# A change to a kernel

A Trainium2 kernel in raw Bass. Each change is traced through the code before it is run; then its result is given, and at the end why.

## The inputs

From the reference program:

~~~python
D_MODEL = 1024
BATCH = 1
SEQ = 256
DEPTH = 1
RET_HEADS = 8
RET_HEAD_DIM = 64
RET_WIDTH = RET_HEADS * RET_HEAD_DIM
RET_CHUNK = 128
MLA_HEADS = 8
MLA_NOPE_DIM = 64
MLA_ROPE_DIM = 32
MLA_V_DIM = 64
MLA_Q_RANK = 256
MLA_KV_RANK = 128
MLA_WIDTH = MLA_HEADS * MLA_V_DIM
MIX_WIDTH = RET_WIDTH + MLA_WIDTH
IN_WIDTH = 4 * RET_WIDTH + MLA_Q_RANK + MLA_KV_RANK + MLA_ROPE_DIM
D_FF = 2816
CONV_WIDTH = 3
Q_BLOCK = 128
ROPE_BASE = 10000.0
EPS = 1e-6
DEPTH_2 = 2
GRID_W = 64
CTX_LEN = 256
LN_EPS = 1e-5
HEAD_DIM = 64
N_HEADS_A = D_MODEL // (2 * HEAD_DIM)
V_DIM = 2 * HEAD_DIM
QK_W = N_HEADS_A * 2 * HEAD_DIM
V_W = N_HEADS_A * V_DIM
ATTN_OUT = V_W
ATTN_SCALE = HEAD_DIM ** -0.5
ROPE_AXIS_PAIRS = HEAD_DIM // 4
CHUNK = 128
SGU_GROUPS = 4
SGU_W = D_MODEL // 2
SGU_GC = SGU_W // SGU_GROUPS
AB_IN = 2 * QK_W + V_W + 2 * SGU_W
AB_OUT = ATTN_OUT + SGU_W
AB_SPLITS = [QK_W, 2 * QK_W, 2 * QK_W + V_W, 2 * QK_W + V_W + SGU_W]
POOL_WINDOWS = (2, 4, 8, 16)
P_HEADS = 8
def setup_inputs(seed=0):
    out = dict(first_inputs(seed))
    for name, value in second_inputs(seed + 1).items():
        if name != "x":
            out[name + "_2"] = value
    return out
def setup_inputs(seed=0):
    import zlib
    import numpy as np
    out = dict(_drawn_inputs(seed))
    spreads = {}
    factors = {'ret_gn_w': 21.324,
     'mla_q_norm_w': 8.0,
     'mla_kv_norm_w': 7.782,
     'ffn_norm_w': 3.328,
     'conv_b': 14.672,
     'ada_b_2': 2.952,
     'diff_lam_2': 5.43,
     'diff_norm_g_2': 21.4,
     'sgu_ln_g_2': 23.136,
     'sgu_ln_b_2': 47.829,
     'sgu_b_2': 7.76,
     'pool_scale_2': 4.804}
    for name, (base, spread) in spreads.items():
        noise = np.random.default_rng([zlib.crc32(name.encode()), seed]).standard_normal(out[name].shape)
        drawn = base * np.exp(spread * noise) if base else spread * noise
        out[name] = __import__('jax').numpy.asarray(drawn.astype(out[name].dtype))
    for name, factor in factors.items():
        out[name] = (out[name] * factor).astype(out[name].dtype)
    return out
~~~

## The kernel

This version passes the check below. Parts that the changes do not touch are left out, as marked.

~~~python
from contextlib import ExitStack
import math
import numpy as np
import concourse.bass as bass
from concourse import mybir
F32 = mybir.dt.float32
U32 = mybir.dt.uint32
I32 = mybir.dt.int32
ALU = mybir.AluOpType
ACT = mybir.ActivationFunctionType
AX = mybir.AxisListType.X
SLOTS = 8
ASLOTS = 4
NEG = -3.0e38
EPS = 1e-6
LN_EPS = 1e-5
ALPHA = 4.0 ** 0.25
LAM_INIT = 0.8 - 0.6 * math.exp(0.0)
TWO_PI = 2.0 * math.pi
C1 = 6.28125
C2 = float(np.float32(np.floor((TWO_PI - C1) * 2.0 ** 20) / 2.0 ** 20))
C3 = float(np.float32(TWO_PI - C1 - C2))
MAGIC = 12582912.0
COLS = {}
def _cols():
    at = 0
    for name, n in (("attn", 8), ("gn", 4), ("qn", 2), ("kvn", 1), ("ffn", 8), ("cw", 132), ("cb", 44),
                    ("dng", 1), ("sgb", 4), ("ps", 8), ("c", 8), ("cc", 8)):
        COLS[name] = at
        at += n
    return at
NCOLS = _cols()
def build(nc, A, out):
    ctx = ExitStack()
    def sb(name, shape, dt=F32):
        return ctx.enter_context(nc.sbuf_tensor(name, shape, dt))
    def sem(name):
        return ctx.enter_context(nc.semaphore(name))
# ... lines 39 to 43 left out
    def bump(s, k):
        keys[id(s)] = s
        count[id(s)] = count.get(id(s), 0) + k
        return (id(s), count[id(s)])
    def flat(toks):
        for t in toks:
            if t is None:
                continue
            if isinstance(t, list):
                yield from flat(t)
            else:
                yield t
    eng = {"pe": nc.tensor, "act": nc.scalar, "dve": nc.vector, "pool": nc.gpsimd, "sp": nc.sync}
    def push(e, fn, after, s=None, k=1):
        for sid, v in flat(after):
            if seen[e].get(sid, 0) < v:
                seen[e][sid] = v
                eng[e].wait_ge(keys[sid], v)
        ins = fn(eng[e])
        if s is None:
            return None
        ins.then_inc(s, k)
        return bump(s, k)
    def last(e):
        n = count.get(id(own[e]), 0)
        return (id(own[e]), n) if n else None
    def V(fn, *after):
        return push("dve", fn, [*after, last("dve")], own["dve"])
    def V0(fn, *after):
        return push("dve", fn, after, own["dve"])
    def G0(fn, *after):
        return push("pool", fn, after, own["pool"])
    def S0(fn, *after):
        return push("act", fn, after, own["act"])
    def S(fn, *after):
        return push("act", fn, [*after, last("act")], own["act"])
    def G(fn, *after):
        return push("pool", fn, [*after, last("pool")], own["pool"])
    def T(fn, *after):
        return push("pe", fn, after)
    def TS(fn, *after):
        return push("pe", fn, after, own["pe"])
    def D(e, o, i, s, *after):
        return push(e, lambda q: q.dma_start(o, i), after, s, 16)
    big = sb("big", [128, 32768])
    ring = sb("ring", [128, SLOTS, 1024])
    hT = sb("hT", [128, 8, 256])
    xr = sb("xr", [128, 2, 1024])
# ... lines 92 to 98 left out
    RT = sb("RT", [128, 3, 256])
# ... lines 100 to 103 left out
    ps = [ctx.enter_context(nc.psum_tensor(f"ps{i}", [128, 512], F32)) for i in range(8)]
    pfree = [None] * 8
    s_slot = [sem(f"s_slot{i}") for i in range(SLOTS)]
    s_aslot = [sem(f"s_aslot{i}") for i in range(ASLOTS)]
    s_ld = [sem(f"s_ld{i}") for i in range(12)]
    s_out = sem("s_out")
    smat = [0]
    def small(n):
        a = smat[0]
        assert a + n <= 512
        smat[0] += n
        return sm[:, a:a + n]
    def small_reset(at=0):
        smat[0] = at
# ... lines 118 to 128 left out
    def peer_src(l):
        r = [A["peer_wq"][l, n] for n in range(16)]
        r += [A["peer_k"][l, n] for n in range(2)]
        r += [A["peer_u"][l, n] for n in range(128)]
        r += [A["peer_v"][l, n] for n in range(128)]
        return r
# ... lines 135 to 141 left out
    def load(n, *after):
        if n < len(src):
            w = src[n].shape[1]
            tile_tok[n] = D("sp", ring[:, n % SLOTS, 0:w], src[n], s_slot[n % SLOTS], *after)
    def take():
        n = nxt[0]
        nxt[0] += 1
        return n, ring[:, n % SLOTS, :], tile_tok[n]
    def release(n, tok):
        load(n + SLOTS, tok)
    t_cols = D("act", cols[:, :], A["cols"], s_ld[0])
    t_x = D("sp", xr[:, :, :], A["x"].rearrange("(t p) d -> p t d", p=128), s_ld[1])
    t_xT = D("sp", hT[:, :, :], A["xT"].rearrange("(k p) t -> p k t", p=128), s_ld[2])
    for n in range(SLOTS):
        load(n)
    def const(n, shape):
        assert shape[0] == 128
        v = n
        return v
    B = {}
    off = [0]
    def region(n):
        a = off[0]
        off[0] += n
        assert off[0] <= 32768, off[0]
        return big[:, a:a + n]
    zi = [G(lambda q: q.memset(ident[:, :], 0.0)), G(lambda q: q.memset(ones[:, :], 1.0))]
# ... lines 169 to 172 left out
    t_eps = [V(lambda q, i=i, v=v: q.memset(eps1[:, i:i + 1], v)) for i, v in
             enumerate((EPS, LN_EPS, math.pi / 2, 0.0))]
    def tmm(o, i, *after):
        return TS(lambda q: q.transpose(o, i, ident[0:i.shape[0], 0:i.shape[0]]), *after)
    def mm(o, l, r, start, stop, sig, *after):
        f = lambda q: q.matmul(o, l, r, start=start, stop=stop)
        return TS(f, *after) if sig else T(f, *after)
# ... lines 180 to 187 left out
    SMKEEP = smat[0]
    atasks = []
    for l in range(2):
        for qn in range(6):
# ... lines 192 to 194 left out
    def aload(n, *after):
        if n < len(atiles):
            l, qn, k = atiles[n]
            atok[n] = D("pool", aring[:, n % ASLOTS, :],
                        A["ada_w"][l, k * 128:(k + 1) * 128, qn * 1024:(qn + 1) * 1024], s_aslot[n % ASLOTS],
                        *after)
    abtok = {}
    s_ab = [sem(f"s_ab{i}") for i in range(4)]
    def abload(i, *after):
        if i < len(atasks):
            l, qn = atasks[i]
            abtok[i] = D("pool", abr[0:1, i % 4, :], A["ada_b"][l:l + 1, qn * 1024:(qn + 1) * 1024],
                         s_ab[i % 4], t_ab, *after)
    for n in range(ASLOTS):
        aload(n)
    for i in range(4):
        abload(i)
    acc_free = [None, None]
    t_ada = {}
    astate = [0, 0]
    def ada_task(bank):
        i = astate[0]
        if i >= len(atasks):
            return
        astate[0] += 1
        l, qn = atasks[i]
        both = l == 0 and qn < 2
        prev = [None, None]
        for k in range(8):
            n = i * 8 + k
            for z in ((0, 1) if both else (0,)):
                a = acc[:, z, :]
                sc = sc_[:, 8 * z + k:8 * z + k + 1]
                w = aring[:, n % ASLOTS, :]
                prior = abr[:, i % 4, :] if k == 0 else a
                prev[z] = V(lambda q, a=a, sc=sc, w=w, prior=prior: q.scalar_tensor_tensor(
                    out=a, in0=w, scalar=sc, in1=prior, op0=ALU.mult, op1=ALU.add),
                    atok[n], t_sc, prev[z], abtok[i] if k == 0 else None, acc_free[z] if k == 0 else None)
            last = prev[1] if both else prev[0]
            aload(n + ASLOTS, last)
            if k == 0:
                abload(i + 4, last)
        if qn in (2, 5):
            r = 32 * (2 * l + (qn == 5))
            for n in range(2):
                t = mm(ps[bank][:, :], ones[:, :], acc[:, 0, n * 512:(n + 1) * 512], True, True, True,
                       prev[0], zi, pfree[bank])
                pfree[bank] = S(lambda q, r=r, n=n: q.activation(gr[r:r + 1, n * 512:(n + 1) * 512],
                                                                 ps[bank][r:r + 1, :], ACT.Copy), t)
                acc_free[0] = t
            t_ada[(l, qn)] = pfree[bank]
        else:
            for z in ((0, 1) if both else (0,)):
                for m in range(8):
                    t = mm(ps[bank][:, m:m + 1], acc[:, z, m * 128:(m + 1) * 128], ones[:, 0:1], True, True,
                           m == 7, prev[z], zi, pfree[bank])
                acc_free[z] = t
                dst = adx[:, qn, :] if z else adc[:, l, {0: 0, 1: 1, 3: 2, 4: 3}[qn], :]
                add = 1.0 if qn in (1, 4) else 0.0
                pfree[bank] = V(lambda q, dst=dst, add=add: q.tensor_scalar(dst, ps[bank][:, 0:8], add, None,
                                                                            ALU.add), t)
                t_ada[(l, qn, z)] = pfree[bank]
# ... lines 257 to 276 left out
    def rms_rstd(x2, n, eps_i, *after):
        o = small(len(x2))
        ss = small(len(x2))
        ta = []
        for i, (x, junk) in enumerate(x2):
            ta.append(S(lambda q, i=i, x=x, junk=junk: q.activation(junk, x, ACT.Square,
                                                                    accum_out=ss[:, i:i + 1]), *after))
        t = V(lambda q: q.tensor_scalar(ss, ss, 1.0 / n, (EPS, LN_EPS)[eps_i], ALU.mult, ALU.add), ta)
        t = S(lambda q: q.activation(ss, ss, ACT.Sqrt), t)
        t = V(lambda q: q.reciprocal(o, ss), t)
        return o, t
    def proj(nchunk, per, width, lhs, banks, evac, ready, extra=None):
        for c in range(nchunk):
            w = width(c)
            bb = banks[c % len(banks)]
            ls = [lhs] + ([extra[0]] if extra and c in extra[1] else [])
            fin = {}
            for p_ in range(per):
                n, sl, tk = take()
                for ks in range(2):
                    k = 2 * p_ + ks
                    for z, L in enumerate(ls):
                        for tb in range(2):
                            lastk = k == 2 * per - 1
                            lastt = ks == 1 and z == len(ls) - 1 and tb == 1
                            b = bb[2 * z + tb]
                            t = mm(ps[b][:, 0:w], L[:, k, tb * 128:(tb + 1) * 128], sl[:, ks * 512:ks * 512 + w],
                                   k == 0, lastk, lastk or lastt, tk, ready, pfree[b] if k == 0 else None)
                            if lastk:
                                fin[(z, tb)] = t
                            if lastt:
                                release(n, t)
            for (z, tb), t in fin.items():
                pfree[bb[2 * z + tb]] = evac(c, z, tb, ps[bb[2 * z + tb]][:, 0:w], t)
    def bc(ap, shape):
        return ap.to_broadcast(shape)
# ... lines 313 to 321 left out
    rmask = region(8 * 384).rearrange("p (h n) -> p h n", h=8)
    amask = region(384)
    sT = region(2 * 384).rearrange("p (a n) -> p a n", a=2)
# ... lines 325 to 329 left out
    t_rm = D("act", rmask, A["rmask"], s_ld[5])
# ... lines 331 to 343 left out
    for cc in (C1, C2, C3):
        t = V(lambda q, cc=cc: q.scalar_tensor_tensor(out=ang, in0=kk_, scalar=-cc, in1=ang, op0=ALU.mult,
                                                      op1=ALU.add), t)
    t = V(lambda q: q.tensor_scalar(ang, ang, 3.1415925, -3.1415925, ALU.min, ALU.max), t)
    ts = S(lambda q: q.activation(cs[:, 1, :, :], ang, ACT.Sin), t)
    t = V(lambda q: q.scalar_tensor_tensor(out=kk_, in0=ang, scalar=-1.0, in1=ang, op0=ALU.mult, op1=ALU.max), t)
    tc = S(lambda q: q.activation(cs[:, 0, :, :], kk_, ACT.Sin, scale=-1.0, bias=eps1[:, 2:3]), t, t_eps)
    t_cs = [ts, tc]
    t_P = {}
    def evA(c, z, tb, p, t):
        w = p.shape[1]
        e = S(lambda q: q.activation(P5[:, tb, c * 512:c * 512 + w], p, ACT.Copy, scale=rs1[:, tb:tb + 1]),
              t, t_rs1)
        t_P[(c, tb)] = e
        if tb == 1:
            ada_task(7)
        return e
    proj(5, 4, lambda c: 512 if c < 4 else 416, hT, [(0, 1), (2, 3)], evA, t_h)
    def rope(dst, xin, heads, half, cosA, sinA, scr, after, vec=V, stride=None):
        cb = bc(cosA.unsqueeze(1), [128, heads, half])
        sbb = bc(sinA.unsqueeze(1), [128, heads, half])
        n = heads * half
        t1, t2, t3, t4 = (s[:, 0:n].rearrange("p (h f) -> p h f", f=half) for s in scr)
        x1, x2 = xin[:, :, 0:half], xin[:, :, half:2 * half]
        a = vec(lambda q: q.tensor_tensor(t1, x1, cb, ALU.mult), *after)
        b = vec(lambda q: q.tensor_tensor(t2, x2, sbb, ALU.mult), *after)
        c = vec(lambda q: q.tensor_tensor(t3, x1, sbb, ALU.mult), *after)
        d = vec(lambda q: q.tensor_tensor(t4, x2, cb, ALU.mult), *after)
        e = vec(lambda q: q.tensor_tensor(dst[:, :, 0:half], t1, t2, ALU.subtract), a, b, c, d)
        f = vec(lambda q: q.tensor_tensor(dst[:, :, half:2 * half], t3, t4, ALU.add), c, d, a, b)
        return [e, f]
# ... lines 375 to 377 left out
    for tb in range(2):
# ... lines 379 to 395 left out
    mv = region(2 * 512).rearrange("p (t n) -> p t n", t=2)
# ... lines 397 to 400 left out
    for (lo, hi, bb) in ((0, 480, (0, 1)), (480, 768, (2, 3))):
        for tb in range(2):
# ... lines 403 to 413 left out
    t_mk = {}
    for c in range(2):
        for tb in range(2):
# ... lines 417 to 433 left out
    for tb in range(2):
# ... lines 435 to 438 left out
        kr = rope(kpe[:, 0:1, :], kin, 1, 16, c2, s2, [s[:, 0:16] for s in (tmpR[:, 3, 0:16], tmpR[:, 3, 16:32],
                  tmpR[:, 3, 32:48], tmpR[:, 3, 48:64])], (t_P[(4, tb)], t_cs, lastm[0]))
        t_mkr[tb] = V(lambda q, tb=tb: q.tensor_copy(mk[:, tb, :, 64:96], bc(kpe[:, 0:1, :], [128, 8, 32])),
                      kr, t_mk[(0, tb)], t_mk[(1, tb)])
        lastm[0] = [t_mqr[tb], t_mkr[tb]]
    t_qkT = transpose_in([[qk[:, tb, k * 128:(k + 1) * 128] for tb in range(2)] for k in range(8)],
                         lambda k: qkT[:, k, :], [2, 3],
                         lambda k, d, p, t: S(lambda q: q.activation(d, p, ACT.Copy), t),
                         lambda k, tb: t_qk[tb])
    sfree = [None, None]
    roT = {0: None, 1: None}
    for h in range(8):
        b = 4 + h % 2
        r = 64 * (h % 2)
        qh, kh = qkT[r:r + 64, h // 2, :], qkT[r:r + 64, 4 + h // 2, :]
        mm(ps[b][:, 0:256], kh[:, 0:128], qh, True, True, False, t_qkT, pfree[b])
        t = mm(ps[b][:, 256:384], kh[:, 128:256], qh[:, 128:256], True, True, True)
        e = V(lambda q, b=b, h=h: q.tensor_tensor(sT[:, h % 2, :], ps[b][:, 0:384], rmask[:, h, :], ALU.mult),
              t, t_rm, sfree[h % 2])
        pfree[b] = e
        v = [P5[:, tb, 1024 + h * 64:1088 + h * 64] for tb in range(2)]
        fr = [pfree[0], pfree[1]] if h == 0 else None
        mm(ps[0][:, h * 64:h * 64 + 64], sT[:, h % 2, 0:128], v[0], True, True, False, e, fr, t_P[(2, 0)],
           t_P[(2, 1)])
        mm(ps[1][:, h * 64:h * 64 + 64], sT[:, h % 2, 128:256], v[0], True, False, False)
        t = mm(ps[1][:, h * 64:h * 64 + 64], sT[:, h % 2, 256:384], v[1], False, True, True)
        sfree[h % 2] = t
    t_mix = {}
    mu, vr = small(16), small(16)
    for tb in range(2):
        t_ro = S(lambda q, tb=tb: q.activation(ro[:, tb, :], ps[tb][:, :], ACT.Copy), t)
        pfree[tb] = t_ro
        v = ro[:, tb, :].rearrange("p (h d) -> p h d", d=64)
        v2 = ro2[:, tb, :].rearrange("p (h d) -> p h d", d=64)
        m, w = mu[:, tb * 8:tb * 8 + 8], vr[:, tb * 8:tb * 8 + 8]
        a = V(lambda q: q.tensor_reduce(m, v, AX, ALU.add), t_ro)
        a = V(lambda q: q.tensor_scalar(m, m, 1.0 / 64, None, ALU.mult), a)
        a = V(lambda q: q.tensor_tensor(v, v, bc(m.unsqueeze(2), [128, 8, 64]), ALU.subtract), a)
        b_ = S(lambda q, tb=tb: q.activation(ro2[:, tb, :], ro[:, tb, :], ACT.Square), a)
        b_ = V(lambda q: q.tensor_reduce(w, v2, AX, ALU.add), b_)
        b_ = V(lambda q: q.tensor_scalar(w, w, 1.0 / 64, EPS, ALU.mult, ALU.add), b_)
        b_ = S(lambda q: q.activation(w, w, ACT.Sqrt), b_)
# ... lines 481 to 487 left out
    t_mqT = transpose_in([[mq[:, tb, h, :] for tb in range(2)] for h in range(8)], lambda h: mqT[:, h, :], [2, 3],
                         lambda k, d, p, t: S(lambda q: q.activation(d, p, ACT.Copy), t, t_qkT),
                         lambda k, tb: [t_mqr[tb], t_mq[(0, tb)]])
    t_mkT = transpose_in([[mk[:, tb, h, :] for tb in range(2)] for h in range(8)], lambda h: mkT[:, h, :], [4, 5],
                         lambda k, d, p, t: V(lambda q: q.tensor_copy(d, p), t, t_mix[("r", 0)], t_mix[("r", 1)],
                                              sfree[0], sfree[1], t_qk[0]),
                         lambda k, tb: t_mkr[tb])
    msc = (64 + 32) ** -0.5
    esb = Bb[:, :, :, :].rearrange("p a b n -> p (a b n)")[:, 0:768].rearrange("p (a n) -> p a n", a=2)
    pT = sT
    assert off[0] <= 32768 - 10240
    mx = small(16).rearrange("p (h t) -> p h t", t=2)
    rsu = small(16).rearrange("p (h t) -> p h t", t=2)
    efree, ptfree = [None, None], [sfree[0], sfree[1]]
    for h in range(8):
        b = 2 + h % 2
        i2 = h % 2
        mm(ps[b][:, 0:128], mqT[:, h, 0:128], mkT[:, h, 0:128], True, True, False, t_mqT, t_mkT, pfree[b])
        t = mm(ps[b][:, 128:384], mqT[:, h, 128:256], mkT[:, h, :], True, True, True)
        e = V(lambda q, b=b, i2=i2: q.scalar_tensor_tensor(out=esb[:, i2, :], in0=ps[b][:, 0:384], scalar=msc,
                                                           in1=amask, op0=ALU.mult, op1=ALU.add),
              t, t_am, efree[i2])
        pfree[b] = e
        m0 = V(lambda q, i2=i2, h=h: q.tensor_reduce(mx[:, h, 0:1], esb[:, i2, 0:128], AX, ALU.max, negate=True), e)
        m1 = V(lambda q, i2=i2, h=h: q.tensor_reduce(mx[:, h, 1:2], esb[:, i2, 128:384], AX, ALU.max, negate=True), e)
        x0 = S(lambda q, i2=i2, h=h: q.activation(esb[:, i2, 0:128], esb[:, i2, 0:128], ACT.Exp,
                                                  bias=mx[:, h, 0:1], accum_out=rsu[:, h, 0:1]), m0, m1)
        x1 = S(lambda q, i2=i2, h=h: q.activation(esb[:, i2, 128:384], esb[:, i2, 128:384], ACT.Exp,
                                                  bias=mx[:, h, 1:2], accum_out=rsu[:, h, 1:2]), m0, m1)
        b2 = 4 + h % 2
        for j in range(3):
            t = tmm(ps[b2][:, j * 128:(j + 1) * 128], esb[:, i2, j * 128:(j + 1) * 128], x0, x1, pfree[b2])
        efree[i2] = t
        e = S(lambda q, b2=b2, i2=i2: q.activation(pT[:, i2, :], ps[b2][:, 0:384], ACT.Copy), t, ptfree[i2])
        pfree[b2] = e
        fr = [pfree[0], pfree[1]] if h == 0 else None
        c = slice(h * 64, h * 64 + 64)
        mm(ps[0][:, c], pT[:, i2, 0:128], mv[:, 0, c], True, True, False, e, fr, list(t_mk.values()))
        mm(ps[1][:, c], pT[:, i2, 128:256], mv[:, 0, c], True, False, False)
        t = mm(ps[1][:, c], pT[:, i2, 256:384], mv[:, 1, c], False, True, True)
        ptfree[i2] = t
    a = V(lambda q: q.reciprocal(rsu.rearrange("p h t -> p (h t)"), rsu.rearrange("p h t -> p (h t)")), x0, x1)
    for tb in range(2):
        o = mixed[:, tb, 512:1024].rearrange("p (h d) -> p h d", d=64)
        pv = ps[tb][:, :].rearrange("p (h d) -> p h d", d=64)
        pfree[tb] = V(lambda q, tb=tb, o=o, pv=pv: q.tensor_tensor(
            o, pv, bc(rsu[:, :, tb:tb + 1], [128, 8, 64]), ALU.mult), a, t)
        t_mix[("m", tb)] = pfree[tb]
    mixT = qkT
    t_mT = transpose_in([[mixed[:, tb, k * 128:(k + 1) * 128] for tb in range(2)] for k in range(8)],
                        lambda k: mixT[:, k, :], [2, 3],
                        lambda k, d, p, t: (S(lambda q: q.activation(d, p, ACT.Copy, scale=wcol("gn", k)), t)
                                            if k < 4 else V(lambda q: q.tensor_copy(d, p), t)),
                        lambda k, tb: t_mix[("r" if k < 4 else "m", tb)])
    t_x1 = {}
    def evO(c, z, tb, p, t):
        e = V(lambda q: q.tensor_tensor(xr[:, tb, c * 512:(c + 1) * 512], xr[:, tb, c * 512:(c + 1) * 512], p,
                                        ALU.add), t, t_x)
        t_x1[(c, tb)] = e
        return e
    proj(2, 4, lambda c: 512, mixT, [(0, 1), (4, 5)], evO, t_mT)
    small_reset(SMKEEP)
    all_x1 = list(t_x1.values())
    rs4, t_rs4 = rms_rstd([(xr[:, tb, :], junk) for tb in range(2)], 1024, 0, all_x1)
    off[0] = 0
    hn = region(2048).rearrange("p (t n) -> p t n", t=2)
# ... lines 554 to 570 left out
    for f in range(22):
# ... lines 572 to 580 left out
        i2 = f % 2
        es, fr = [], []
# ... lines 583 to 588 left out
        for half in range(2):
# ... lines 590 to 592 left out
            for j in (1, 2):
                e = V(lambda q: q.scalar_tensor_tensor(out=o[:, j:256], in0=p[:, 0:256 - j],
                                                       scalar=wcol("cw", (2 - j) * 44 + ff), in1=o[:, j:256],
                                                       op0=ALU.mult, op1=ALU.add), fr)
            es.append(e)
        pfree[b] = es
        s_ = S(lambda q, i2=i2: q.activation(sg[:, i2, :], cv[:, i2, 0:256], ACT.Silu), es[0], sfree2[i2])
        e = V(lambda q, i2=i2, f=f: q.tensor_tensor(aT[:, f, :], sg[:, i2, :], cv[:, i2, 256:512], ALU.mult),
              s_, es[1])
        cfree[i2] = [e]
        sfree2[i2] = e
        t_aT.append(e)
        if f % 3 == 1:
            ada_task(7)
    while astate[0] < len(atasks):
        ada_task(7)
    for k in range(22):
        n, sl, tk = take()
        for tb in range(2):
            for c in range(2):
                b = 2 * tb + c
                t = mm(ps[b][:, :], aT[:, k, tb * 128:(tb + 1) * 128], sl[:, c * 512:(c + 1) * 512], k == 0, k == 21,
                       tb + c == 2, tk, t_aT[k], pfree[b] if k == 0 else None)
        release(n, t)
    tx = []
    for tb in range(2):
        for c in range(2):
            b = 2 * tb + c
            pfree[b] = V(lambda q, tb=tb, c=c, b=b: q.tensor_tensor(
                xr[:, tb, c * 512:(c + 1) * 512], xr[:, tb, c * 512:(c + 1) * 512], ps[b][:, :], ALU.add), t)
            tx.append(pfree[b])
    small_reset(SMKEEP)
# ... lines 625 to 628 left out
    def modulated(l, which, ready, banks=(4, 5)):
        shc, scc = adc[:, l, 2 * which, :], adc[:, l, 2 * which + 1, :]
        ta = [t_ada[(l, 3 * which, 0)], t_ada[(l, 3 * which + 1, 0)]]
        def ev(k, d, p, t):
            if k // 2 % 2:
                return S(lambda q: q.activation(d, p, ACT.Identity, scale=scc[:, k:k + 1], bias=shc[:, k:k + 1]),
                         t, ta)
            return V(lambda q: q.tensor_scalar(d, p, scc[:, k:k + 1], shc[:, k:k + 1], ALU.mult, ALU.add), t, ta)
        return transpose_in([[xr[:, tb, k * 128:(k + 1) * 128] for tb in range(2)] for k in range(8)],
                            lambda k: hT[:, k, :], list(banks), ev, lambda k, tb: ready[tb])
    s_row = [sem(f"s_row{i}") for i in range(8)]
    nrow = [0]
    def rowload(dst, r, *after, w=1024):
        i = nrow[0] % 8
        nrow[0] += 1
        return D("act", dst, A["rows"][r:r + 1, 0:w].to_broadcast([128, w]), s_row[i], *after)
    def residual_ln(l, j, ybanks, yt, region_guard, base, grow_r, gtok):
        off[0] = base
        gb = region(1024)
# ... lines 648 to 664 left out
        for tb in range(2):
# ... lines 666 to 689 left out
    Q = region(2048).rearrange("p (t n) -> p t n", t=2)
    K = region(2048).rearrange("p (t n) -> p t n", t=2)
    VV = region(4096).rearrange("p (t n) -> p t n", t=4)
    KC = region(2048).rearrange("p (t n) -> p t n", t=2)
    U = region(1024).rearrange("p (t n) -> p t n", t=2)
    GV = region(1024).rearrange("p (t n) -> p t n", t=2)
# ... lines 696 to 698 left out
    QT = region(2048).rearrange("p (k t) -> p k t", k=8)
    KT = region(4096).rearrange("p (k t) -> p k t", k=8)
# ... lines 701 to 703 left out
    ex = region(4 * 512).rearrange("p (a n) -> p a n", a=4)
    eT = region(2 * 512).rearrange("p (a n) -> p a n", a=2)
    MB = region(3072).rearrange("p (t n) -> p t n", t=2)
# ... lines 707 to 716 left out
    lam = small(1)
# ... lines 718 to 725 left out
    t_lamn = V(lambda q: q.tensor_scalar(lam, lam, LAM_INIT, None, ALU.subtract), a)
# ... lines 727 to 753 left out
        for tb in range(2):
# ... lines 755 to 760 left out
    cpv = lambda k, d, p, t: V(lambda q: q.tensor_copy(d, p), t)
    t_QT = transpose_in([[Q[:, tb, k * 128:(k + 1) * 128] for tb in range(2)] for k in range(8)],
                        lambda k: QT[:, k, :], [0, 1], cp, lambda k, tb: tR[("q", tb, k // 4)])
    t_KT = transpose_in([[KC[:, tb, k * 128:(k + 1) * 128] for tb in range(2)] for k in range(8)],
                        lambda k: KT[:, k, 0:256], [2, 3], cpv, lambda k, tb: tB[(2 + k // 4, 1, tb)])
    t_KT += transpose_in([[K[:, tb, k * 128:(k + 1) * 128] for tb in range(2)] for k in range(8)],
                         lambda k: KT[:, k, 256:512], [4, 5], cp, lambda k, tb: tR[("k", tb, k // 4)])
    AO = Q
    n = 0
    nm_ = small(32)
    rz = small(64)
    exf, etf = [None, None], [None, None]
    t_ao = {}
    tvv = [tB[(c, z, tb)] for c in (4, 5) for z in (0, 1) for tb in (0, 1)]
    for h in range(8):
        for tb in range(2):
            i2 = n % 2
            bb = (0, 1) if i2 == 0 else (2, 3)
            base = 2 * n
            ms = []
            for m in range(2):
                r = 64 * m
                t = mm(ps[bb[m]][:, :], QT[r:r + 64, h, tb * 128:(tb + 1) * 128], KT[r:r + 64, h, :], True, True, True,
                       t_QT, t_KT, pfree[bb[m]])
                ms.append(V(lambda q, m=m, bb=bb, base=base: q.tensor_reduce(nm_[:, base + m:base + m + 1],
                          ps[bb[m]][:, :], AX, ALU.max, negate=True), t))
            xs = []
            for m in range(2):
                e = S(lambda q, m=m, bb=bb, base=base, i2=i2: q.activation(
                    ex[:, 2 * i2 + m, :], ps[bb[m]][:, :], ACT.Exp, bias=nm_[:, base + m:base + m + 1],
                    accum_out=rz[:, base + m:base + m + 1]), ms[m], exf[i2])
                pfree[bb[m]] = e
                xs.append(e)
            a = V(lambda q, base=base: q.reciprocal(rz[:, base:base + 2], rz[:, base:base + 2]), xs)
            a1 = V(lambda q, base=base: q.tensor_scalar(rz[:, base + 1:base + 2], rz[:, base + 1:base + 2], lam,
                                                        None, ALU.mult), a, t_lamn)
            a2 = V(lambda q, i2=i2, base=base: q.tensor_scalar(ex[:, 2 * i2 + 1, :], ex[:, 2 * i2 + 1, :],
                                                               rz[:, base + 1:base + 2], None, ALU.mult), a1)
            a3 = V(lambda q, i2=i2, base=base: q.scalar_tensor_tensor(
                out=ex[:, 2 * i2, :], in0=ex[:, 2 * i2, :], scalar=rz[:, base:base + 1], in1=ex[:, 2 * i2 + 1, :],
                op0=ALU.mult, op1=ALU.add), a2)
            b = 4 + i2
            for j in range(4):
                t = tmm(ps[b][:, j * 128:(j + 1) * 128], ex[:, 2 * i2, j * 128:(j + 1) * 128], a3, pfree[b])
            exf[i2] = t
            e = S(lambda q, b=b, i2=i2: q.activation(eT[:, i2, :], ps[b][:, :], ACT.Copy), t, etf[i2])
            pfree[b] = e
            b = 6 + i2
            for j in range(4):
                t = mm(ps[b][:, 0:128], eT[:, i2, j * 128:(j + 1) * 128], VV[:, j, h * 128:(h + 1) * 128], j == 0,
                       j == 3, j == 3, e, tvv, pfree[b] if j == 0 else None)
            etf[i2] = t
            pfree[b] = V(lambda q, b=b, tb=tb, h=h: q.tensor_copy(AO[:, tb, h * 128:(h + 1) * 128],
                                                                  ps[b][:, 0:128]), t, t_QT)
            t_ao[(h, tb)] = pfree[b]
            n += 1
    small_reset(SMKEEP)
    hr_ = small(16)
    t_mb = {}
    for tb in range(2):
        ta = []
        sq = KC[:, tb, :]
        e = S(lambda q, tb=tb, sq=sq: q.activation(sq, AO[:, tb, :], ACT.Square),
              [t_ao[(h, tb)] for h in range(8)], t_KT)
        w = hr_[:, 8 * tb:8 * tb + 8]
        e = V(lambda q, w=w, sq=sq: q.tensor_reduce(w, sq.rearrange("p (h d) -> p h d", d=128), AX, ALU.add), e,
              list(t_ao.values()), t)
        e = V(lambda q, w=w: q.tensor_scalar(w, w, 1.0 / 128, LN_EPS, ALU.mult, ALU.add), e)
        e = S(lambda q, w=w: q.activation(w, w, ACT.Sqrt), e)
# ... lines 830 to 834 left out
    for tb in range(2):
        a2 = ag[:, 2 * tb:2 * tb + 2]
# ... lines 837 to 848 left out
        fr = []
# ... lines 850 to 854 left out
        pfree[tb] = fr
# ... lines 856 to 858 left out
    MT = big[:, 2048:2048 + 3072].rearrange("p (k t) -> p k t", k=12)
# ... lines 860 to 868 left out
        pfree[b] = None
# ... lines 870 to 917 left out
        prev = [rg]
# ... lines 919 to 965 left out
        def route_b(tb, t_g, tz):
            gt = ij[:, 2, :].rearrange("p (h c) -> p h c", c=16)
            t_g = S(lambda q: q.activation(ij[:, 2, :], ij[:, 2, :], ACT.Exp), t_g)
            t_z = V(lambda q: q.tensor_reduce(zs, gt, AX, ALU.add), t_g)
            t_z = V(lambda q: q.reciprocal(zs, zs), t_z)
            t_g = V(lambda q: q.tensor_tensor(gt, gt, bc(zs.unsqueeze(2), [128, 8, 16]), ALU.mult), t_z)
            for z in range(3):
                t = tmm(ps[0][:, z * 128:(z + 1) * 128], ij[:, z, :], tz, t_g, t_id, pfree[0])
            pfree[0] = V(lambda q: q.tensor_copy(
                RT[:, :, tb * 128:(tb + 1) * 128], ps[0][:, 0:384].rearrange("p (z t) -> p z t", z=3)), t)
            rtok.append(pfree[0])
            prev[0] = [pfree[0], t, tz, t_g]
# ... lines 978 to 980 left out
        def upass(j2, guard):
            b = 1 + (j2 // 2) % 2
            for d in range(2):
                n, sl, tk = take()
                for k in range(8):
                    t = mm(ps[b][:, d * 256:(d + 1) * 256], sl[:, k * 128:(k + 1) * 128], hT[:, k, :], k == 0, k == 7,
                           k == 7, tk, t_hT, pfree[b] if k == 0 and d == 0 else None)
                release(n, t)
            pfree[b] = S(lambda q, b=b, j2=j2: q.activation(Sx[:, j2:j2 + 2, :].rearrange("p j t -> p (j t)"),
                                                           ps[b][:, :], ACT.Gelu_apprx_tanh), t, guard)
            t_S[j2 // 2] = pfree[b]
# ... lines 992 to 1018 left out
        def vpass(j):
            n, sl, tk = take()
            for tb in range(2):
                for c in range(2):
                    b = 4 + 2 * tb + c
                    t = mm(ps[b][:, :], Sx[:, j, tb * 128:(tb + 1) * 128], sl[:, c * 512:(c + 1) * 512], j == 0,
                           j == 127, tb + c == 2, tk, t_W[j // 64][16 * tb:16 * tb + 16],
                           pfree[b] if j == 0 else None)
            release(n, t)
            if j == 127:
                vt.append(t)
        for tb in range(2):
# ... lines 1031 to 1056 left out
    def evP(c, z, tb, p, t):
        t_pp[(c, tb)] = S(lambda q: q.activation(pp[:, tb, c * 512:(c + 1) * 512], p, ACT.Copy), t, t_x5)
        return t_pp[(c, tb)]
# ... lines 1060 to 1064 left out
        for tb in range(2):
# ... lines 1066 to 1094 left out
    t = D("sp", o_v, xr[:, :, :], s_out, t_x7)
    push("sp", lambda q: q.wait_ge(s_out, 16), [])
    ctx.close()
def _shape_constants():
# ... lines 1099 to 1114 left out
    col = np.tile(np.arange(64, dtype=f), 4)
# ... lines 1116 to 1128 left out
def _two_k(w, width=512):
    k, n = w.shape
    nc_ = -(-n // width)
    o = np.zeros((nc_, k // 256, 128, 2, width), w.dtype)
    v = w.reshape(k // 256, 2, 128, n)
    for c in range(nc_):
        part = v[:, :, :, c * width:(c + 1) * width]
        o[c, :, :, :, 0:part.shape[3]] = part.transpose(0, 2, 1, 3)
    return o.reshape(-1, 128, 2 * width)
def _by_col(w):
    k, n = w.shape
    return np.ascontiguousarray(w.reshape(k // 128, 128, n // 128, 128).transpose(2, 1, 0, 3)).reshape(
        n // 128, 128, (k // 128) * 128)
def _col(v):
    return np.asarray(v).reshape(-1, 128).T
def kernel(**inputs):
# ... lines 1145 to 1148 left out
    I = {k: _np.asarray(v) for k, v in inputs.items()}
# ... lines 1150 to 1192 left out
    for name, v in a.items():
        v = _np.ascontiguousarray(v)
        arrays[f"in_{name}"] = v
        aps[name] = nc.dram_tensor(f"in_{name}", v.shape, _mybir.dt.from_np(v.dtype), kind="ExternalInput").ap()
    o = nc.dram_tensor("out_0", (256, 1024), _mybir.dt.float32, kind="ExternalOutput").ap()
# ... lines 1198 to 1201 left out
~~~

## The check

Each version is built for the chip and then run in the instruction-level simulator with its race detector on. The run must end, and the outputs must be finite and agree with the reference within bounds. A version can fail by a data race, a semaphore race, a deadlock, NaN or inf, wrong values, a read of memory that it has not written, or a refusal by the build. The simulator fills memory that was never written with NaN and refuses most reads of bytes that still belong to an earlier tile. The race detector takes semaphore waits and drains, with what follows from them, as order. Queue order serves between TensorE's matmuls and transposes, except in the row-tile case below; on another engine it does not order a compute instruction's write after an earlier compute instruction's read, whatever the distance. It also counts as data races, when nothing orders them, two engines on one PSUM bank and 32-partition quadrant, reads included; two matmuls from different row tiles of one tiling mode into one bank and quadrant; and two Pool instructions in which different Q7 cores both read or both write the same 16 partitions, the cores being counted from each operand's start partition. A wait on an engine's compute instruction covers its earlier compute instructions. Most reads of SBUF or PSUM bytes last written under another tensor's name are refused, padding included.

## Change 1, to the kernel above

~~~diff
--- before.py
+++ after.py
@@ -150,7 +150,7 @@
     def release(n, tok):
         load(n + SLOTS, tok)
     t_cols = D("act", cols[:, :], A["cols"], s_ld[0])
-    t_x = D("sp", xr[:, :, :], A["x"].rearrange("(t p) d -> p t d", p=128), s_ld[1])
+    t_x = t_x0 = D("sp", xr[:, :, :], A["x"].rearrange("(t p) d -> p t d", p=128), s_ld[1])
     t_xT = D("sp", hT[:, :, :], A["xT"].rearrange("(k p) t -> p k t", p=128), s_ld[2])
     for n in range(SLOTS):
         load(n)
@@ -212,7 +212,8 @@
     acc_free = [None, None]
     t_ada = {}
     astate = [0, 0]
-    def ada_task(bank):
+    apend = []
+    def ada_sum():
         i = astate[0]
         if i >= len(atasks):
             return
@@ -234,6 +235,11 @@
             aload(n + ASLOTS, last)
             if k == 0:
                 abload(i + 4, last)
+        apend.append((l, qn, both, prev))
+    def ada_fold(bank):
+        if not apend:
+            return
+        l, qn, both, prev = apend.pop(0)
         if qn in (2, 5):
             r = 32 * (2 * l + (qn == 5))
             for n in range(2):
@@ -356,7 +362,10 @@
               t, t_rs1)
         t_P[(c, tb)] = e
         if tb == 1:
-            ada_task(7)
+            if c != 4:
+                ada_fold(7)
+            if c != 3:
+                ada_sum()
         return e
     proj(5, 4, lambda c: 512 if c < 4 else 416, hT, [(0, 1), (2, 3)], evA, t_h)
     def rope(dst, xin, heads, half, cosA, sinA, scr, after, vec=V, stride=None):
@@ -447,22 +456,28 @@
                          lambda k, tb: t_qk[tb])
     sfree = [None, None]
     roT = {0: None, 1: None}
-    for h in range(8):
+    t_e = {}
+    def ret_scores(h):
         b = 4 + h % 2
         r = 64 * (h % 2)
         qh, kh = qkT[r:r + 64, h // 2, :], qkT[r:r + 64, 4 + h // 2, :]
         mm(ps[b][:, 0:256], kh[:, 0:128], qh, True, True, False, t_qkT, pfree[b])
         t = mm(ps[b][:, 256:384], kh[:, 128:256], qh[:, 128:256], True, True, True)
-        e = V(lambda q, b=b, h=h: q.tensor_tensor(sT[:, h % 2, :], ps[b][:, 0:384], rmask[:, h, :], ALU.mult),
-              t, t_rm, sfree[h % 2])
-        pfree[b] = e
+        t_e[h] = pfree[b] = V(lambda q: q.tensor_tensor(sT[:, h % 2, :], ps[b][:, 0:384], rmask[:, h, :], ALU.mult),
+                              t, t_rm, sfree[h % 2])
+    def ret_values(h):
         v = [P5[:, tb, 1024 + h * 64:1088 + h * 64] for tb in range(2)]
         fr = [pfree[0], pfree[1]] if h == 0 else None
-        mm(ps[0][:, h * 64:h * 64 + 64], sT[:, h % 2, 0:128], v[0], True, True, False, e, fr, t_P[(2, 0)],
+        mm(ps[0][:, h * 64:h * 64 + 64], sT[:, h % 2, 0:128], v[0], True, True, False, t_e[h], fr, t_P[(2, 0)],
            t_P[(2, 1)])
         mm(ps[1][:, h * 64:h * 64 + 64], sT[:, h % 2, 128:256], v[0], True, False, False)
-        t = mm(ps[1][:, h * 64:h * 64 + 64], sT[:, h % 2, 256:384], v[1], False, True, True)
-        sfree[h % 2] = t
+        sfree[h % 2] = mm(ps[1][:, h * 64:h * 64 + 64], sT[:, h % 2, 256:384], v[1], False, True, True)
+        return sfree[h % 2]
+    ret_scores(0)
+    for h in range(8):
+        if h < 7:
+            ret_scores(h + 1)
+        t = ret_values(h)
     t_mix = {}
     mu, vr = small(16), small(16)
     for tb in range(2):
@@ -499,33 +514,44 @@
     mx = small(16).rearrange("p (h t) -> p h t", t=2)
     rsu = small(16).rearrange("p (h t) -> p h t", t=2)
     efree, ptfree = [None, None], [sfree[0], sfree[1]]
-    for h in range(8):
-        b = 2 + h % 2
-        i2 = h % 2
+    t_x, t_p = {}, {}
+    def mla_scores(h):
+        b, i2 = 2 + h % 2, h % 2
         mm(ps[b][:, 0:128], mqT[:, h, 0:128], mkT[:, h, 0:128], True, True, False, t_mqT, t_mkT, pfree[b])
         t = mm(ps[b][:, 128:384], mqT[:, h, 128:256], mkT[:, h, :], True, True, True)
-        e = V(lambda q, b=b, i2=i2: q.scalar_tensor_tensor(out=esb[:, i2, :], in0=ps[b][:, 0:384], scalar=msc,
-                                                           in1=amask, op0=ALU.mult, op1=ALU.add),
+        e = V(lambda q: q.scalar_tensor_tensor(out=esb[:, i2, :], in0=ps[b][:, 0:384], scalar=msc,
+                                               in1=amask, op0=ALU.mult, op1=ALU.add),
               t, t_am, efree[i2])
         pfree[b] = e
-        m0 = V(lambda q, i2=i2, h=h: q.tensor_reduce(mx[:, h, 0:1], esb[:, i2, 0:128], AX, ALU.max, negate=True), e)
-        m1 = V(lambda q, i2=i2, h=h: q.tensor_reduce(mx[:, h, 1:2], esb[:, i2, 128:384], AX, ALU.max, negate=True), e)
-        x0 = S(lambda q, i2=i2, h=h: q.activation(esb[:, i2, 0:128], esb[:, i2, 0:128], ACT.Exp,
-                                                  bias=mx[:, h, 0:1], accum_out=rsu[:, h, 0:1]), m0, m1)
-        x1 = S(lambda q, i2=i2, h=h: q.activation(esb[:, i2, 128:384], esb[:, i2, 128:384], ACT.Exp,
-                                                  bias=mx[:, h, 1:2], accum_out=rsu[:, h, 1:2]), m0, m1)
-        b2 = 4 + h % 2
+        m0 = V0(lambda q: q.tensor_reduce(mx[:, h, 0:1], esb[:, i2, 0:128], AX, ALU.max, negate=True), e)
+        m1 = V0(lambda q: q.tensor_reduce(mx[:, h, 1:2], esb[:, i2, 128:384], AX, ALU.max, negate=True), e)
+        x0 = S0(lambda q: q.activation(esb[:, i2, 0:128], esb[:, i2, 0:128], ACT.Exp,
+                                       bias=mx[:, h, 0:1], accum_out=rsu[:, h, 0:1]), m0, m1)
+        x1 = S0(lambda q: q.activation(esb[:, i2, 128:384], esb[:, i2, 128:384], ACT.Exp,
+                                       bias=mx[:, h, 1:2], accum_out=rsu[:, h, 1:2]), m0, m1)
+        t_x[h] = [x0, x1]
+    def mla_turn(h):
+        b2, i2 = 4 + h % 2, h % 2
         for j in range(3):
-            t = tmm(ps[b2][:, j * 128:(j + 1) * 128], esb[:, i2, j * 128:(j + 1) * 128], x0, x1, pfree[b2])
+            t = tmm(ps[b2][:, j * 128:(j + 1) * 128], esb[:, i2, j * 128:(j + 1) * 128], t_x[h], pfree[b2])
         efree[i2] = t
-        e = S(lambda q, b2=b2, i2=i2: q.activation(pT[:, i2, :], ps[b2][:, 0:384], ACT.Copy), t, ptfree[i2])
-        pfree[b2] = e
+        t_p[h] = pfree[b2] = S(lambda q: q.activation(pT[:, i2, :], ps[b2][:, 0:384], ACT.Copy), t, ptfree[i2])
+    def mla_values(h):
+        i2 = h % 2
         fr = [pfree[0], pfree[1]] if h == 0 else None
         c = slice(h * 64, h * 64 + 64)
-        mm(ps[0][:, c], pT[:, i2, 0:128], mv[:, 0, c], True, True, False, e, fr, list(t_mk.values()))
+        mm(ps[0][:, c], pT[:, i2, 0:128], mv[:, 0, c], True, True, False, t_p[h], fr, list(t_mk.values()))
         mm(ps[1][:, c], pT[:, i2, 128:256], mv[:, 0, c], True, False, False)
-        t = mm(ps[1][:, c], pT[:, i2, 256:384], mv[:, 1, c], False, True, True)
-        ptfree[i2] = t
+        ptfree[i2] = mm(ps[1][:, c], pT[:, i2, 256:384], mv[:, 1, c], False, True, True)
+        return ptfree[i2]
+    for h in range(10):
+        if h < 8:
+            mla_scores(h)
+        if 1 <= h < 9:
+            mla_turn(h - 1)
+        if h >= 2:
+            t = mla_values(h - 2)
+    x0, x1 = t_x[7]
     a = V(lambda q: q.reciprocal(rsu.rearrange("p h t -> p (h t)"), rsu.rearrange("p h t -> p (h t)")), x0, x1)
     for tb in range(2):
         o = mixed[:, tb, 512:1024].rearrange("p (h d) -> p h d", d=64)
@@ -542,7 +568,7 @@
     t_x1 = {}
     def evO(c, z, tb, p, t):
         e = V(lambda q: q.tensor_tensor(xr[:, tb, c * 512:(c + 1) * 512], xr[:, tb, c * 512:(c + 1) * 512], p,
-                                        ALU.add), t, t_x)
+                                        ALU.add), t, t_x0)
         t_x1[(c, tb)] = e
         return e
     proj(2, 4, lambda c: 512, mixT, [(0, 1), (4, 5)], evO, t_mT)
@@ -602,10 +628,11 @@
         cfree[i2] = [e]
         sfree2[i2] = e
         t_aT.append(e)
-        if f % 3 == 1:
-            ada_task(7)
-    while astate[0] < len(atasks):
-        ada_task(7)
+        if f % 2 == 1:
+            ada_fold(7)
+        if f % 2 == 0 and f < 18:
+            ada_sum()
+    assert astate[0] == len(atasks) and not apend
     for k in range(22):
         n, sl, tk = take()
         for tb in range(2):
@@ -772,48 +799,56 @@
     exf, etf = [None, None], [None, None]
     t_ao = {}
     tvv = [tB[(c, z, tb)] for c in (4, 5) for z in (0, 1) for tb in (0, 1)]
-    for h in range(8):
-        for tb in range(2):
-            i2 = n % 2
-            bb = (0, 1) if i2 == 0 else (2, 3)
-            base = 2 * n
-            ms = []
-            for m in range(2):
-                r = 64 * m
-                t = mm(ps[bb[m]][:, :], QT[r:r + 64, h, tb * 128:(tb + 1) * 128], KT[r:r + 64, h, :], True, True, True,
-                       t_QT, t_KT, pfree[bb[m]])
-                ms.append(V(lambda q, m=m, bb=bb, base=base: q.tensor_reduce(nm_[:, base + m:base + m + 1],
-                          ps[bb[m]][:, :], AX, ALU.max, negate=True), t))
-            xs = []
-            for m in range(2):
-                e = S(lambda q, m=m, bb=bb, base=base, i2=i2: q.activation(
-                    ex[:, 2 * i2 + m, :], ps[bb[m]][:, :], ACT.Exp, bias=nm_[:, base + m:base + m + 1],
-                    accum_out=rz[:, base + m:base + m + 1]), ms[m], exf[i2])
-                pfree[bb[m]] = e
-                xs.append(e)
-            a = V(lambda q, base=base: q.reciprocal(rz[:, base:base + 2], rz[:, base:base + 2]), xs)
-            a1 = V(lambda q, base=base: q.tensor_scalar(rz[:, base + 1:base + 2], rz[:, base + 1:base + 2], lam,
-                                                        None, ALU.mult), a, t_lamn)
-            a2 = V(lambda q, i2=i2, base=base: q.tensor_scalar(ex[:, 2 * i2 + 1, :], ex[:, 2 * i2 + 1, :],
-                                                               rz[:, base + 1:base + 2], None, ALU.mult), a1)
-            a3 = V(lambda q, i2=i2, base=base: q.scalar_tensor_tensor(
-                out=ex[:, 2 * i2, :], in0=ex[:, 2 * i2, :], scalar=rz[:, base:base + 1], in1=ex[:, 2 * i2 + 1, :],
-                op0=ALU.mult, op1=ALU.add), a2)
-            b = 4 + i2
-            for j in range(4):
-                t = tmm(ps[b][:, j * 128:(j + 1) * 128], ex[:, 2 * i2, j * 128:(j + 1) * 128], a3, pfree[b])
-            exf[i2] = t
-            e = S(lambda q, b=b, i2=i2: q.activation(eT[:, i2, :], ps[b][:, :], ACT.Copy), t, etf[i2])
-            pfree[b] = e
-            b = 6 + i2
-            for j in range(4):
-                t = mm(ps[b][:, 0:128], eT[:, i2, j * 128:(j + 1) * 128], VV[:, j, h * 128:(h + 1) * 128], j == 0,
-                       j == 3, j == 3, e, tvv, pfree[b] if j == 0 else None)
-            etf[i2] = t
-            pfree[b] = V(lambda q, b=b, tb=tb, h=h: q.tensor_copy(AO[:, tb, h * 128:(h + 1) * 128],
-                                                                  ps[b][:, 0:128]), t, t_QT)
-            t_ao[(h, tb)] = pfree[b]
-            n += 1
+    xs_, te_ = {}, {}
+    def da_scores(n):
+        h, tb, i2, base = n // 2, n % 2, n % 2, 2 * n
+        bb = (0, 1) if i2 == 0 else (2, 3)
+        ms, xs = [], []
+        for m in range(2):
+            r = 64 * m
+            t = mm(ps[bb[m]][:, :], QT[r:r + 64, h, tb * 128:(tb + 1) * 128], KT[r:r + 64, h, :], True, True, True,
+                   t_QT, t_KT, pfree[bb[m]])
+            ms.append(V0(lambda q: q.tensor_reduce(nm_[:, base + m:base + m + 1], ps[bb[m]][:, :], AX, ALU.max,
+                                                   negate=True), t))
+        for m in range(2):
+            e = S0(lambda q: q.activation(ex[:, 2 * i2 + m, :], ps[bb[m]][:, :], ACT.Exp,
+                                          bias=nm_[:, base + m:base + m + 1],
+                                          accum_out=rz[:, base + m:base + m + 1]), ms[m], exf[i2])
+            pfree[bb[m]] = e
+            xs.append(e)
+        xs_[n] = xs
+    def da_turn(n):
+        i2, base = n % 2, 2 * n
+        a = V(lambda q: q.reciprocal(rz[:, base:base + 2], rz[:, base:base + 2]), xs_[n])
+        a1 = V(lambda q: q.tensor_scalar(rz[:, base + 1:base + 2], rz[:, base + 1:base + 2], lam,
+                                         None, ALU.mult), a, t_lamn)
+        a2 = V(lambda q: q.tensor_scalar(ex[:, 2 * i2 + 1, :], ex[:, 2 * i2 + 1, :],
+                                         rz[:, base + 1:base + 2], None, ALU.mult), a1)
+        a3 = V(lambda q: q.scalar_tensor_tensor(
+            out=ex[:, 2 * i2, :], in0=ex[:, 2 * i2, :], scalar=rz[:, base:base + 1], in1=ex[:, 2 * i2 + 1, :],
+            op0=ALU.mult, op1=ALU.add), a2)
+        b = 4 + i2
+        for j in range(4):
+            t = tmm(ps[b][:, j * 128:(j + 1) * 128], ex[:, 2 * i2, j * 128:(j + 1) * 128], a3, pfree[b])
+        exf[i2] = t
+        te_[n] = pfree[b] = S(lambda q: q.activation(eT[:, i2, :], ps[b][:, :], ACT.Copy), t, etf[i2])
+    def da_values(n):
+        h, tb, i2 = n // 2, n % 2, n % 2
+        b = 6 + i2
+        for j in range(4):
+            t = mm(ps[b][:, 0:128], eT[:, i2, j * 128:(j + 1) * 128], VV[:, j, h * 128:(h + 1) * 128], j == 0,
+                   j == 3, j == 3, te_[n], tvv, pfree[b] if j == 0 else None)
+        etf[i2] = t
+        t_ao[(h, tb)] = pfree[b] = V(lambda q: q.tensor_copy(AO[:, tb, h * 128:(h + 1) * 128], ps[b][:, 0:128]),
+                                     t, t_QT)
+        return t
+    for n in range(18):
+        if n < 16:
+            da_scores(n)
+        if 1 <= n < 17:
+            da_turn(n - 1)
+        if n >= 2:
+            t = da_values(n - 2)
     small_reset(SMKEEP)
     hr_ = small(16)
     t_mb = {}
~~~

### Trace

1. Hunks in diff order.
 - `t_x = t_x0 = D(...)`: a second name for the x load's token.
 - `ada_task` becomes `ada_sum` (DVE sums into `acc`, queued in `apend`) and `ada_fold(bank)` (PE reads of `acc`, evacuation to `gr`, `adx`, `adc`).
 - `evA`: fold when `c != 4`, sum when `c != 3`; bank 7.
 - Retention: `ret_scores(h+1)` ahead of `ret_values(h)`; banks 4, 5, 0, 1, `sT`.
 - MLA: three-stage pipeline; banks 2 to 5, 0, 1; `esb`, `pT`, `mx`, `rsu`; `V0`/`S0` replace `V`/`S` on the reduces and exps; `t_x` is rebound to a dict.
 - `evO` waits `t_x0`.
 - FFN: fold on odd f, sum on even f below 18, then an assert.
 - Differential attention: three-stage pipeline; banks 0 to 7, `ex`, `eT`, `nm_`, `rz`.

2. Name `t_x`. The printed later reader is `evO`, which now takes `t_x0`. Python binds closures late, so `evO` would otherwise have met the dict; the new name closes that for the printed lines. Earlier unseen readers run before the rebinding and still get the token.

3. `ada_sum` and `ada_fold` as a pair. There is one `acc`, `[:, 0, :]` and `[:, 1, :]`, with no double buffer per task. The first sum step (k == 0) writes `acc` after `acc_free[z]`, which only a fold sets. So each task's fold must be emitted before the next task's sum, or the guard names an older fold. This rule is to be tested against both call sites.

4. `evA`, tb == 1, with c = 0..4:
 - c=0: fold finds `apend` empty; sum of task 0.
 - c=1: fold 0, then sum 1, guarded by fold 0's `acc_free`. Task 1 is `both`, if tasks run in (l, qn) order, and both z are guarded.
 - c=2: fold 1, sum 2.
 - c=3: fold 2, no sum; `apend` is empty.
 - c=4: no fold, sum 3. `acc_free[0]` is fold 2's token, so this write is ordered. `apend` now holds task 3.
 So the projection ends with four sums and three folds.

5. Is task 3 folded before the FFN? `ada_fold` is a name new in this diff, and its only calls are in `evA` and in the FFN loop. No unchanged line can call it. Task 3 stays pending.

6. FFN loop. The test order is `if f % 2 == 1: ada_fold(7)` and then `if f % 2 == 0 and f < 18: ada_sum()`.
 - f=0: no fold; `ada_sum` starts task 4. Its k == 0 step writes `acc[:, 0, :]` from `abr`, waiting on `acc_free[0]`, still fold 2's token. Task 3's total is overwritten although nothing has read it.
 - f=1: `apend.pop(0)` gives task 3; the fold's matmuls read `acc[:, 0, ...]`, now the target of task 4's DVE writes.
 - f=2: sum 5 overwrites task 4. f=3: fold 4 reads it. The one-task lag persists through the middle trips.
 - f=16: the ninth sum call; with twelve tasks (two l, six qn) the index is already 12 and it returns. The eight tasks 4 to 11 were started at f = 0, 2, ..., 14.
 - Folds at f = 1, 3, ..., 17 take tasks 3 to 11; f=19 and f=21 find nothing.
 The assert holds: the sums are exhausted and `apend` is empty. The build is not stopped there.

7. Is the f=1 read ordered against task 4's writes? The fold waits for `prev[0]` (task 3's last DVE value), `zi` and `pfree[bank]`. `prev[0]` is task 3's token, older than all of task 4's. `pfree[7]` comes from fold 2, also older. PE could have learned of a later DVE value through f=1's own matmuls: lines 572 to 588 are partly left out, but the printed release is `pfree[b] = es`, whose tokens are issued before `ada_sum` in the same f. Tokens of f=0's `es` therefore precede task 4's writes in DVE order. `t_aT` is waited only after the loop. Among the printed waits, none makes PE wait for task 4's eight `scalar_tensor_tensor` writes.

8. Could the write at f=0 instead be ordered after the read? The write waits for `atok`, `t_sc`, `abtok`, fold 2 and its own chain, none a product of fold 3. Neither direction is ordered. The Trainium skill's architecture page states that the engines run independently and synchronize only through semaphores, and that unsynced concurrent access to the same memory is a hazard. This is a DVE write against a PE read of the same SBUF bytes, a data race. Whatever the timing, fold 3 cannot be sure of task 3's sum, so wrong modulation values would follow too.

9. Is the collision dependent on `atasks` order in the unseen lines? Task 4 always writes z = 0 of `acc`, and task 3's fold always reads z = 0, in either branch (`acc[:, 0, ...]` for gates, z in `(0,)` otherwise). The order does not matter.

10. Retention. Scores(h+1) write `sT[(h+1)%2]` after `sfree`, set by values(h-1) in the previous trip. h=0: scores 0, 1, values 0. h=4: scores 5 into slot 1 after values 3. h=7: values only. Banks 4 and 5 wait for the DVE evacuation via `pfree[b]`. Closed by `t, t_rm, sfree[h % 2]`.

11. MLA. Trip 0 runs scores 0; trip 1 scores 1, turn 0; trip 4 scores 4, turn 3, values 2; trip 9 values 7. `esb` slot for scores 4 waits `efree[0]` from turn 2, emitted in trip 3. `pT` for turn 3 waits `ptfree[1]` from values 1, also trip 3. `V0` reduces wait for `e` and write distinct `mx` columns; `S0` exps wait for both reduces, so the in-place write of `esb` follows their reads. The final reciprocal waits x0 and x1 of head 7, which cover the earlier exps. Clean.

12. Differential attention. Trip 5: scores 5 wait `exf[1]` from turn 3 (trip 4) and `pfree` of banks 2, 3; turn 4 waits `etf[0]` from values 2 (trip 4); values 3 follow, their bank 7 released by values 1's copy. Each exp waits its bank's reduce through `ms[m]`, so ACT and DVE do not meet in a bank. Trip 17 runs values 15 only. `AO` writes wait `t_QT`. Clean.

13. Weighing. The attention pipelines close. The certain fault is the pending task 3: summed at c=4, not folded before f=0's sum reuses `acc`. It gives first an unordered DVE write and PE read of `acc`, and behind that wrong ada values in `gr` or `adc`. With the race detector on, the race is expected to be met before any output comparison, so the forecast is a data race.

Verdict before the run: it fails with a data race (chance of passing: 3 in 100).

### Result

The version failed with a data race.

~~~text
RaceCondition: Single-core race (core 0)
WRITE(big) without proper synchronization with prior op READ(big) which is PE instruction #381, but this WRITE is only synchronized with PE instructions through #364.
Prior Instruction I-1592 :  PE Matmult out=[dt.float32@ps7_set:[[512, 128], [1, 1]]] in=[dt.float32@ones_set:[[128, 128], [1, 1]], dt.float32@big_set+26624:[[32768, 128], [1, 128]]] start_tensor_calc=True stop_tensor_calc=True tile_size=(128, 128) tile_position=(0, 0) 
Current Instruction I-1509 : DVE TensorScalarPtr wait:S[s_dve]>=207 out=[dt.float32@big_set+26624:[[32768, 128], [1, 1024]]] in=[dt.float32@big_set+22528:[[32768, 128], [1, 1024]], dt.float32@sm_set:[[512, 128], [1, 1]], dt.float32@big_set+28672:[[32768, 128], [1, 1024]]] op0=AluOpType.mult reverse0=False op1=AluOpType.add reverse1=False apply_transpose=False is_tensor_scalar_addr=False is_scalar_tensor_tensor=True is_tensor_tensor_scan=False negate_second_output=False  update:S[s_dve]++1
~~~

## Trying a fix

Steps 5 to 8 found this. I-1509 is likely task 4's first sum, writing `acc` at `big_set+26624`; I-1592 is likely task 3's pending fold reading it. The write covers PE through #364, the read is #381. A repair must emit each fold before the next sum.

~~~diff
--- before.py
+++ after.py
@@ -629,5 +629,5 @@
         sfree2[i2] = e
         t_aT.append(e)
-        if f % 2 == 1:
+        if f % 2 == 0:
             ada_fold(7)
         if f % 2 == 0 and f < 18:
~~~

At f=0 fold 3 now precedes sum 4, whose first write waits for that fold through `acc_free[0]`. Folds 4 to 11 follow at f=2 to 16, each ahead of the next sum. With twelve tasks the f=16 sum returns and the assert holds. Each fold waits only for an earlier sum and evacuation, so no cycle arises. Bank 7 served both parities before the change. The main risk is a hidden race in the reworked attention. Chance of passing: 88 in 100.

The patched version passed the check.

The run bears out that issuing each fold before the next sum removes the race; "must" in the try holds only while `acc` has one copy, since a second copy with its own guard would be another repair. The line that places `acc` in `big` is left out; the shapes, the operands and bank 7 of the two reported instructions fit a `k == 0` sum and a fold. The patched version was not run on a chip. The patch cures the fault and keeps the split. It gives up the trip between a fold and the next sum, which now waits for the same trip's fold. "Each fold waits only for an earlier sum and evacuation" is false: it also waits for `zi`. The attention hunks were not tested alone.

## Why change 1 failed

The deciding rule is in the code: `acc` has one copy and `acc_free[z]` is set only in a fold, so a sum may reuse `acc` only behind the pending fold's token. Before the change `ada_task` issued sum and fold in one call, which kept this order. A chip could give wrong values: the next task can overwrite an unread sum. Not run on a chip.

The trace in hindsight. The forecast was right. Step 6, with steps 7 and 8, found the cause.

Step 6 is false in time: "Task 3's total is overwritten although nothing has read it". Only issue order puts the write first; the message reports the matmul as the prior operation, so that read preceded the write. Step 8's "wrong modulation values would follow too" and step 13's "behind that wrong ada values" are likewise not shown by this run.

Step 7 rested partly on left-out FFN lines and on `pfree[7]` coming from fold 2; the message's limit settles the write side. The patched version keeps the changes of steps 2 and 10 to 12 and passed with them together, which bears those steps out under the simulator.

To carry over. When a task is split into a producing and a consuming half around one unduplicated buffer, list the calls of both halves across every call site, including the hand-over between loops, and check that each refill is issued after the consumer that sets its guard and waits for that consumer.
